# A change to a kernel

A Trainium2 kernel in raw Bass. Each change is traced through the code before it is run; then its result is given, and at the end why.

## The inputs

From the reference program:

~~~python
D_MODEL = 2048
BATCH = 1
SEQ = 256
DEPTH = 1
CTX_LEN = 256
GRID_W = 64
N_BRANCH = 4
BRANCH_W = D_MODEL // N_BRANCH
GROUP_W = 128
N_GROUPS = BRANCH_W // GROUP_W
N_IN_SLICES = 8
IN_W = N_IN_SLICES * BRANCH_W
POOL_WINDOWS = (2, 4, 8, 16)
CHUNK = 128
CONV_W = 4
LRU_C = 8.0
NA_HEADS = N_GROUPS
NA_HEAD_DIM = GROUP_W
NA_WIN_R = 8
NA_WIN_C = 16
D_FF = -(-(8 * D_MODEL) // (3 * 256)) * 256
EPS = 1e-6
NEG_INF = -1e30
kernel_name = "hybrid_pool_sgu_rglru_natten_gated_merge"
_drawn_inputs = setup_inputs
def setup_inputs(seed: int = 0) -> dict:
    key = jax.random.key(seed)
    ks = jax.random.split(key, 32)
    f32 = jnp.float32
    D = D_MODEL
    def nrm(k, shape, std):
        return jax.random.normal(k, shape, f32) * std
    a_c = jax.random.uniform(ks[21], (DEPTH, 2, BRANCH_W), f32, 0.9, 0.999)
    a_base = a_c ** (1.0 / LRU_C)
    return {
        "x": nrm(ks[0], (BATCH, SEQ, D), 1.0),
        "c": nrm(ks[1], (BATCH, D), 1.0),
        "ctx": nrm(ks[2], (BATCH, CTX_LEN, D), 1.0),
        "c_ctx": nrm(ks[3], (D,), 1.0),
        "w_mod": nrm(ks[4], (DEPTH, D, 6 * D), 0.5 * D ** -0.5),
        "b_mod": nrm(ks[5], (DEPTH, 6 * D), 0.02),
        "g_mix": 1.0 + nrm(ks[6], (DEPTH, D), 0.02),
        "g_ffn": 1.0 + nrm(ks[7], (DEPTH, D), 0.02),
        "g_final": 1.0 + nrm(ks[8], (D,), 0.02),
        "w_in": nrm(ks[9], (DEPTH, D, IN_W), D ** -0.5),
        "w_pool": nrm(ks[10], (DEPTH, N_GROUPS, GROUP_W, GROUP_W), GROUP_W ** -0.5),
        "pool_scale": 1.0 + nrm(ks[11], (DEPTH, BRANCH_W), 0.1),
        "gmlp_ln_g": 1.0 + nrm(ks[12], (DEPTH, BRANCH_W), 0.02),
        "w_sp": nrm(ks[13], (DEPTH, N_GROUPS, CHUNK, CHUNK), CHUNK ** -0.5),
        "b_sp": 1.0 + nrm(ks[14], (DEPTH, N_GROUPS, CHUNK), 0.1),
        "conv_w": nrm(ks[15], (DEPTH, CONV_W, BRANCH_W), CONV_W ** -0.5),
        "conv_b": nrm(ks[16], (DEPTH, BRANCH_W), 0.02),
        "w_rg": nrm(ks[17], (DEPTH, 2, N_GROUPS, GROUP_W, GROUP_W), GROUP_W ** -0.5),
        "b_rg": nrm(ks[18], (DEPTH, 2, BRANCH_W), 0.1),
        "w_ig": nrm(ks[19], (DEPTH, 2, N_GROUPS, GROUP_W, GROUP_W), GROUP_W ** -0.5),
        "b_ig": nrm(ks[20], (DEPTH, 2, BRANCH_W), 0.1),
        "lru_lam": jnp.log(a_base) - jnp.log1p(-a_base),
        "rpb": nrm(ks[22], (DEPTH, NA_HEADS, 2 * NA_WIN_R - 1, 2 * NA_WIN_C - 1), 0.1),
        "w_branch": nrm(ks[23], (DEPTH, N_BRANCH, BRANCH_W, D), BRANCH_W ** -0.5),
        "w_gate": nrm(ks[24], (DEPTH, D, N_BRANCH, D), D ** -0.5),
        "w_out": nrm(ks[25], (DEPTH, D, D), D ** -0.5),
        "w_ffn_gate": nrm(ks[26], (DEPTH, D, D_FF), D ** -0.5),
        "w_ffn_up": nrm(ks[27], (DEPTH, D, D_FF), D ** -0.5),
        "w_ffn_down": nrm(ks[28], (DEPTH, D_FF, D), D_FF ** -0.5),
    }
def setup_inputs(seed=0):
    import zlib
    import numpy as np
    out = dict(_drawn_inputs(seed))
    spreads = {}
    factors = {'g_mix': 5.79,
     'g_ffn': 33.597,
     'g_final': 23.021,
     'pool_scale': 14.576,
     'gmlp_ln_g': 67.16,
     'b_sp': 14.015,
     'b_rg': 23.971,
     'b_ig': 20.673,
     'rpb': 200.0,
     'conv_b': 10.387}
    for name, (base, spread) in spreads.items():
        noise = np.random.default_rng([zlib.crc32(name.encode()), seed]).standard_normal(out[name].shape)
        drawn = base * np.exp(spread * noise) if base else spread * noise
        out[name] = __import__('jax').numpy.asarray(drawn.astype(out[name].dtype))
    for name, factor in factors.items():
        out[name] = (out[name] * factor).astype(out[name].dtype)
    return out
~~~

## The kernel

This version passes the check below. Parts that the changes do not touch are left out, as marked.

~~~python
from contextlib import ExitStack
import numpy as np
import concourse.bass as bass
from concourse import mybir
F32 = mybir.dt.float32
F32R = mybir.dt.float32r
ALU = mybir.AluOpType
ACT = mybir.ActivationFunctionType
AX_X = mybir.AxisListType.X
P = 128
D = 2048
T = 256
KT = D // P
BW = 512
# ... lines 15 to 18 left out
RING = 4
PC = 2 * BW
# ... lines 21 to 45 left out
BLK = NB * 8 + NB * 2
OUT0 = MIX0 + 4 * BLK
FFN0 = OUT0 + 4 * 8
# ... lines 49 to 54 left out
PA_BMOD, PA_GMIX, PA_GFFN = 0, 96, 112
PB_PS, PB_CW, PB_CB, PB_BR, PB_BI, PB_LAM = 0, 4, 20, 24, 32, 40
# ... lines 57 to 65 left out
class Own:
    def __init__(self, eng, sem):
        self.eng, self.sem, self.n, self.i, self.per = eng, sem, 0, None, 0
    def did(self, ins):
        ins.then_inc(self.sem, 1)
        self.n += 1
        return ins
    def wait(self, back=0):
        n = self.n - back
        self.eng.wait_ge(self.sem, n if self.i is None else n + self.i * self.per)
# ... lines 76 to 82 left out
def build(nc, x, c, ctx, c_ctx, w_mod, b_mod, g_mix, g_ffn, g_final, w_in, w_pool, pool_scale,
# ... lines 84 to 86 left out
    with ctxs:
# ... lines 88 to 92 left out
        HI = sb("HI", [P, RING, PC], F32R)
        LO = sb("LO", [P, RING, PC], F32R)
        H = sb("H", [P, 2, KT, 2, T], F32R)
        HX = H[:, 1, :, :, :]
# ... lines 97 to 100 left out
        CST = sb("CST", [P, CST_N])
        IDENT = CST[:, 0:P]
        PA = sb("PA", [P, P])
        PB = sb("PB", [P, PB_N])
        MC1 = sb("MC1", [P, 2 * KT, 2])
        A1 = sb("A1", [P, KT, 2])
        MC2 = sb("MC2", [P, 4 * KT])
        A2 = sb("A2", [P, KT])
        EPSC = sb("EPSC", [P, 1])
        ST = sb("ST", [P, 64])
        LRC = sb("LRC", [P, 8, 8])
        MR = sb("MR", [P, 2, BW])
        ACCM = sb("ACCM", [P, 2, BW])
        ATT = sb("ATT", [P, 8704])
# ... lines 115 to 124 left out
        MG = ATT[:, 4096:8192].rearrange("p (f e) -> p f e", f=4)
# ... lines 126 to 130 left out
        BR = sb("BR", [P, 12896])
        XTOK = BR[:, 0:8192].rearrange("p (s n) -> p s n", s=4)
        MROW = BR[:, 8192:9216]
        RAWX = BR[:, 9216:12288].rearrange("p (s e) -> p s e", s=3)
        CROW = BR[0:2 * KT, 8192:8320]
        SCP = BR[:, 12288:12800].rearrange("p (k n) -> p k n", k=KT)
        PICK = BR[:, 12800:12802]
        LP = BR[:, 0:2080].rearrange("p (g s w) -> p g s w", g=G4, s=2)
        LG = BR[:, 2080:3104]
        RC = BR[:, 2080:3104].rearrange("p (g t) -> p g t", g=G4)
        U = BR[:, 3104:4128].rearrange("p (g t) -> p g t", g=G4)
        V = BR[:, 4128:5152].rearrange("p (s n) -> p s n", s=2)
        ZP = BR[:, 5152:6240].rearrange("p (g w) -> p g w", g=G4)
        Z = BR[:, 6240:7264].rearrange("p (b e) -> p b e", b=2)
        YF = BR[:, 7264:8288].rearrange("p (g t) -> p g t", g=G4)
        PR = BR[:, 6240:8288].rearrange("p (u e) -> p u e", u=4)
        SW = BR[:, 8288:11360].rearrange("p (m n) -> p m n", m=24)
        WSPT = BR[:, 11360:11872].rearrange("p (g n) -> p g n", g=G4)
        LNG = BR[:, 11872:12384]
# ... lines 150 to 156 stand in the diff
        ACCB = BR[:, 10368:11904].rearrange("p (s e) -> p s e", s=3)
        JUNK = ATT[:, 8192:8704]
        TMP = ATT[:, 7168:8192].rearrange("p (s n) -> p s n", s=2)
        DG = ATT[:, 7168:7424].rearrange("p (s n) -> p s n", s=2)
        GROW = (MR[:, 0, :], MR[:, 1, :], ACCM[:, 0, :], ACCM[:, 1, :])
        GROWS = (MR.rearrange("p s e -> p (s e)"), ACCM.rearrange("p s e -> p (s e)"))
        GFB = BR[:, 10368:12416]
# ... lines 164 to 169 stand in the diff
            slot = p % MOD_RING
            extra = (MR.rearrange("p s e -> p (s e)"), ACCM.rearrange("p s e -> p (s e)"), RAW[:, 2, :], RAW[:, 3, :])
            return RAWX[:, slot, :] if slot < 3 else extra[slot - 3]
        def flat(ap):
            return ap.rearrange("p (b e) -> p b e", b=2)
        toeplitz = nc.dram_tensor("toeplitz_rows", [NB * NDR * GRID * PITCH], F32, kind="Internal").ap()
        landed = [sem(f"piece_landed{s}") for s in range(RING)]
        mod1_landed = [sem(f"mod1_landed{s}") for s in range(MOD_RING)]
        keys_landed = [sem(f"keys_landed{s}") for s in range(2)]
        hi_done = sem("hi_done")
        lo_done = sem("lo_done")
        used = sem("piece_used")
        own_a, own_v = sem("act_own"), sem("dve_own")
        S = {}
        def s(name):
            if name not in S:
                S[name] = sem(name)
            return S[name]
# ... lines 188 to 195 left out
        def _(sp):
# ... lines 197 to 206 left out
            def piece(p, j, view, q, col):
                sp.wait_ge(lo_done, p + 1)
                sp.dma_start(RAW[:, j % RING, :].rearrange("p (t n) -> p t n", t=2),
                             view[:, q, :, bass.ds(col, BW)]).then_inc(landed[j % RING], 16)
            sp.dma_start(CROW[0:KT, :], c[0].rearrange("(a n) -> a n", n=P)).then_inc(s("crow_in"), 16)
            sp.dma_start(CROW[KT:2 * KT, :], c_ctx.rearrange("(a n) -> a n", n=P)).then_inc(s("crow_in"), 16)
            sp.dma_start(CST[:, :], cst).then_inc(s("cst_in"), 16)
            tokens = (ctx[0, 0:P, :], ctx[0, P:T, :], x[0, 0:P, :], x[0, P:T, :])
            for k in range(4):
                sp.dma_start(XTOK[:, k, :], tokens[k]).then_inc(s(f"tokens{k}"), 16)
# ... lines 217 to 249 left out
            with sp.Fori(1, FC - 1) as m:
# ... lines 251 to 253 left out
                for j in range(8):
                    sp.wait_ge(lo_done, base + 8 + j + 1)
                    sp.dma_start(RAW[:, j % RING, :].rearrange("p (t n) -> p t n", t=2),
                                 v_fd[:, bass.ds(m * 2 - 2 + j % 2, 1), :, j // 2 * BW:j // 2 * BW + BW])\
                        .then_inc(landed[j % RING], 16)
# ... lines 259 to 277 left out
        def _(pool):
# ... lines 279 to 287 left out
]
            for dst, r0, src in rows:
                n = src.shape[0]
                pool.dma_start(dst[r0:r0 + n, :], src).then_inc(s("rows_in"), 16)
# ... lines 292 to 296 left out
            pool.dma_start(toeplitz.rearrange("(r c m) -> r c m", r=NB * NDR, c=GRID),
                           RP.unsqueeze(1).to_broadcast([NB * NDR, GRID, PITCH])).then_inc(s("toeplitz_out"), 16)
            pool.wait_ge(s("h_free"), 1)
            pool.wait_ge(s("toeplitz_out"), 16)
            for half in range(2):
                for h in range(NB):
                    src = bass.AP(toeplitz.tensor, (h * NDR + 1 - half) * GRID * PITCH + GRID - 1,
                                  [[PITCH - 1, GRID], [GRID * PITCH, 6], [1, GRID]])
                    pool.dma_start(TB[half * GRID:(half + 1) * GRID, h, :, :], src).then_inc(s("tb_in"), 16)
# ... lines 306 to 309 left out
            pool.dma_start(LNG, gmlp_ln_g.to_broadcast([P, BW])).then_inc(s("small_in"), 16)
            pool.dma_start(BSP, b_sp.rearrange("a g n -> a (g n)").to_broadcast([P, BW])).then_inc(s("small_in"), 16)
            pool.dma_start(RC.rearrange("p g t -> p (g t)"), rc.rearrange("(a n) -> a n", a=1).to_broadcast([P, 4 * T]))\
                .then_inc(s("small_in"), 16)
            def mod_group(g, slots, ring, landed):
                for k in range(KT):
                    pool.wait_ge(s("mod_used"), g * KT + (k + 3 - ring))
                    pool.dma_start(slots[:, k % ring, :], w_mod[0, k * P:(k + 1) * P, bass.ds(2 * D + g * BW, BW)])\
                        .then_inc(s(f"{landed}{k % ring}"), 16)
            with pool.Fori(0, EARLY) as g:
                mod_group(g, MR, 2, "mod_landed")
            pool.wait_ge(s("branches_made"), 1)
            with pool.Fori(EARLY, 9) as g:
                mod_group(g, MR4, 4, "mod4_landed")
            for t in range(2):
                pool.dma_start(XM[:, t, :], x[0, t * P:(t + 1) * P, :]).then_inc(s("x_again"), 16)
            with pool.Fori(9, 16) as g:
# ... lines 327 to 333 stand in the diff
        @block.scalar
        def _(act):
            own = Own(act, own_a)
            def key_high(p):
                act.wait_ge(keys_landed[p % 2], 16 * (p // 2 + 1))
                act.wait_ge(used, p + 1)
                act.activation(HI[:, p % RING, :], RAW[:, p % 2, :], ACT.Copy).then_inc(hi_done, 1)
            def high(base4, j):
                act.wait_ge(landed[j % RING], base4 * 16 + 16 * (j // 4 + 1 - 16 // RING))
                act.wait_ge(used, base4 * 4 + j + 1)
                act.activation(HI[:, j % RING, :], RAW[:, j % RING, :], ACT.Copy).then_inc(hi_done, 1)
            act.wait_ge(s("consts_set"), 1)
            act.wait_ge(s("c_turned"), 1)
            act.activation(ST[:, 16:48], ps[:, 6, 0:2 * KT], ACT.Sigmoid).then_inc(s("sigc"), 1)
            def input_context(q):
# ... lines 349 to 352 left out
                for k in (2 * q, 2 * q + 1):
                    i = act.activation(XT[:, 0, k, :], XT[:, 0, k, :], ACT.Identity, scale=A1[:, k, 1:2], bias=MC1[:, k, 1:2])
                i.then_inc(s("hc_float"), 1)
            def input_high(q):
                act.wait_ge(s("hc_float"), q + 1)
                act.wait_ge(s("h_float"), q + 1)
                act.activation(H[:, :, 2 * q:2 * q + 2, 0, :], XT[:, :, 2 * q:2 * q + 2, :], ACT.Copy).then_inc(s("h_hi"), 1)
            for k in range(4):
                act.wait_ge(s(f"tokens{k}"), 16)
                act.activation(ATT[:, k * D:(k + 1) * D], XTOK[:, k, :], ACT.Square, accum_out=ST[:, k:k + 1])\
                    .then_inc(s("ssq"), 1)
            act.wait_ge(s("ssq"), 4)
            act.activation(ST[:, 4:8], ST[:, 0:4], ACT.Sqrt, bias=EPSC[:, 0:1], scale=1.0 / D).then_inc(s("rms"), 1)
            for b in range(0, 16, 2):
                act.wait_ge(s("x_turned"), b + 1)
                act.activation(XT[:, b // 8, b % 4 * 4:b % 4 * 4 + 4, b // 4 % 2 * P:b // 4 % 2 * P + P],
                               ps[:, b % 4, :].rearrange("p (k t) -> p k t", k=4), ACT.Copy).then_inc(s("xt_act"), 1)
            for q in range(4):
# ... lines 371 to 373 left out
                for part in range(2):
# ... lines 375 to 377 left out
                    act.activation(MROW[:, part * BW:(part + 1) * BW], ps[:, 6, :], ACT.Copy).then_inc(s("mrow"), 1)
# ... lines 379 to 386 left out
            def evac_win(n):
                sl = WIN_ORDER[n]
                if sl != S_LRU:
                    act.wait_ge(used, 14 + 4 if n == 0 else 8 * n + 8 + 4)
# ... lines 391 to 399 left out
                elif sl == S_LRU:
                    for g in range(G4):
                        if g < 3:
                            act.wait_ge(s("lru_slice"), g + 1)
                        else:
                            act.wait_ge(used, 8 * n + 8 + 4)
# ... lines 406 to 420 left out
            def gate(f, n, b):
                act.wait_ge(used, f * BLK + (MIX0 + 8 * n + 8 + 4))
# ... lines 423 to 428 left out
                act.activation(flat(S4[:, n, :]), pair(b), ACT.Sigmoid).then_inc(s("gate_read"), 1)
            def straight(w):
# ... lines 431 to 436 left out
                if w == 18:
# ... lines 438 to 440 left out
                    act.activation(LRC[:, 1, :], LRC[:, 0, :], ACT.Exp, scale=-1.0).then_inc(s("explam"), 1)
# ... lines 442 to 445 left out
                if w == 55:
                    act.wait_ge(s("v_stats"), 1)
                    act.activation(ST[:, 32:34], ST[:, 28:32].rearrange("p (t e) -> p t e", e=2)[:, :, 1], ACT.Sqrt,
                                   bias=EPSC[:, 0:1]).then_inc(s("v_std"), 1)
                for half, w0 in enumerate((ATT_A, ATT_B)):
                    if w == w0 + 4:
                        for u in range(4):
                            act.wait_ge(s("row_max"), 4 * half + u + 1)
                            act.activation(PR[:, u, :], ps[:, 4 + u, :], ACT.Exp, bias=ST[:, 8 + u:9 + u],
                                           accum_out=ST[:, 12 + u:13 + u]).then_inc(s("exps"), 1)
                    if w == w0 + 11:
                        for u in range(4):
                            act.wait_ge(s("p_turned"), 4 * half + u + 1)
                            if half:
                                act.wait_ge(s("att_av"), 2)
                            act.activation(PT[:, u // 2, :, u % 2 * P:u % 2 * P + P],
                                           ps[:, 4 + u, :].rearrange("p (j t) -> p j t", j=4), ACT.Copy).then_inc(s("pt"), 1)
                    if w == w0 + 16:
                        for hh in range(2):
                            act.wait_ge(s("att_av"), 2 * half + hh + 1)
                            act.wait_ge(used, 8 * 3 + 8 + 4)
                            act.activation(Y[:, 12 + 2 * half + hh, 0, :], ps[:, 4 + 2 * hh, 0:T], ACT.Copy).then_inc(s("att_hi"), 1)
                if w == SMALL_MM + 4:
                    act.wait_ge(s("pool_mm"), 1)
                    for g in range(G4):
                        act.activation(Y[:, g, 0, :], ps[:, 4 + g // 2, g % 2 * T:g % 2 * T + T], ACT.Copy,
                                       scale=PB[:, PB_PS + g:PB_PS + g + 1]).then_inc(s("pool_hi"), 1)
                if w == SMALL_MM + 5:
                    act.wait_ge(s("sgu_float"), 1)
                    act.activation(Y[:, 4:8, 0, :], YF, ACT.Copy).then_inc(s("sgu_hi"), 1)
                if w == 70:
                    act.wait_ge(s("gelu_arg"), 1)
                    act.activation(S4[:, 3, :], S4[:, 3, :], ACT.Sigmoid, scale=2.0 * (2.0 / np.pi) ** 0.5).then_inc(s("gelu_sig"), 1)
                for g in range(G4):
                    if w == LRU_AT[g] + 4:
                        for d in range(2):
# ... lines 482 to 488 left out
                            act.activation(LT[:, d, 0, :], ps[:, 4 + 2 * d, :], ACT.Sigmoid, bias=PB[:, PB_BR + col:PB_BR + col + 1]).then_inc(s("lru_r"), 1)
                            act.activation(LT[:, d, 1, :], ps[:, 5 + 2 * d, :], ACT.Sigmoid, bias=PB[:, PB_BI + col:PB_BI + col + 1]).then_inc(s("lru_i"), 1)
                    if w == LRU_AT[g] + 5:
                        for d in range(2):
# ... lines 493 to 495 left out
                            act.activation(LT[:, d, 2, :], LT[:, d, 0, :], ACT.Tanh, scale=LRC[:, 6, col:col + 1]).then_inc(s("lru_t"), 1)
                            act.activation(LT[:, d, 3, :], LT[:, d, 0, :], ACT.Exp, scale=LRC[:, 7, col:col + 1]).then_inc(s("lru_e"), 1)
                    if w == LRU_AT[g] + 8:
                        for d in range(2):
                            act.wait_ge(s("lru_w"), 2 * g + d + 1)
                            act.activation(LT[:, d, 2, :], LT[:, d, 2, :], ACT.Sqrt).then_inc(s("lru_s"), 1)
                    if w == LRU_AT[g] + 11:
                        act.wait_ge(s("lru_float"), g + 1)
                        act.activation(Y[:, 8 + g, 0, :], HS, ACT.Copy).then_inc(s("lru_hi"), 1)
                if w in (75, 83, 91, 99):
                    gate(0, (w - 75) // 8, 2 * ((w - 75) // 8 % 2))
            for w in range(16, 104):
                high((WIN0 + w) // 4, w % 4)
                straight(w)
            with act.Fori(1, 4) as f:
                for w in range(BLK):
                    high(f * (BLK // 4) + (MIX0 + w) // 4, w % 4)
# ... lines 513 to 515 left out
                    if w == MG_TURN_AT + 5:
                        act.wait_ge(s("mg_turned"), f)
                        act.activation(MG[:, bass.ds(f - 1, 1), :].rearrange("p o (b e) -> p (o b) e", b=2), pair(6), ACT.Copy)\
                            .then_inc(s("mg_set"), 1)
            def merged(f):
                src = pair(6).rearrange("p b e -> p (b e)") if f == 3 else MG[:, f, :]
                return src.rearrange("p (k t) -> p k t", k=4)
            def merged_high(f):
# ... lines 524 to 527 left out
                act.wait_ge(used, MIX0 + 3 * BLK + 32 + 4)
                act.activation(HX[:, 4 * f:4 * f + 4, 0, :], merged(f), ACT.Copy).then_inc(s("mg_hi"), 1)
            def gate1_rows(half):
                act.wait_ge(s("gate1_spread"), 1)
                act.activation(GROWS[half], pair(4 + 2 * half).rearrange("p b e -> p (b e)"), ACT.Copy).then_inc(s("gate1_rows"), 1)
            def square(n):
                act.wait_ge(s("xm_new"), n + 1)
                for t in range(2):
                    if n or t:
# ... lines 537 to 546 stand in the diff
                for j in range(8):
                    w = 8 * n + j
                    high((OUT0 + 8 * n) // 4, j)
                    if w == 5:
                        merged_high(3)
                    if w in (9, 10):
# ... lines 553 to 581 stand in the diff
                act.wait_ge(s("hid_turned"), m + 1)
                act.activation(hid[:, :, 0, :], pair(2).rearrange("p b (k t) -> p (b k) t", k=2), ACT.Copy).then_inc(s("hid_hi"), 1)
            for w in range(10, 16):
                high(FFN0 // 4, w)
                if w == 11:
                    ffn_gate(0, FFN0 + 7)
            with act.Fori(1, FC - 1) as m:
                base = LOOP0 - 24 + m * 24
                for w in range(24):
                    high((LOOP0 - 24) // 4 + m * 6, w)
# ... lines 592 to 595 left out
            for w in range(32):
                high(PRE0 // 4, w)
# ... lines 598 to 603 left out
            for i in range(8):
                n, t = i // 2, i % 2
                if i == 6:
                    act.activation(ST[:, 63:64], EPSC[:, 0:1], ACT.Sqrt)
# ... lines 608 to 610 left out
                act.activation(JUNK, XM[:, t, n * BW:(n + 1) * BW], ACT.Square,
                               accum_out=ST[:, t * 4 + n:t * 4 + n + 1]).then_inc(s("sqf"), 1)
                if n == 3:
# ... lines 614 to 618 left out
                    act.activation(OTOK[:, 0, t, :], OTOK[:, 0, t, :], ACT.Copy, scale=ST[:, 10 + t:11 + t]).then_inc(s("rows_act"), 1)
        @block.vector
        def _(dve):
            own = Own(dve, own_v)
            tt, ts, stt = dve.tensor_tensor, dve.tensor_scalar, dve.scalar_tensor_tensor
            def key_low(p):
                dve.wait_ge(hi_done, p + 1)
                tt(LO[:, p % RING, :], RAW[:, p % 2, :], HI[:, p % RING, :], ALU.subtract).then_inc(lo_done, 1)
            def low(p, j):
                dve.wait_ge(hi_done, p + 1)
                tt(LO[:, j % RING, :], RAW[:, j % RING, :], HI[:, j % RING, :], ALU.subtract).then_inc(lo_done, 1)
            dve.memset(EPSC[:, :], EPS).then_inc(lo_done, 1)
# ... lines 631 to 638 left out
            own.did(dve.reduce_sum(PICK, IDENT.rearrange("p (g j) -> p j g", g=4)[:, 0:2, :], AX_X)); own.wait()
# ... lines 640 to 646 left out
            def mod1_columns(q, part):
                dve.wait_ge(s("mod1_turned"), 2 * q + part + 1)
                rows = ps[:, 7, 64 + 16 * q + 8 * part:72 + 16 * q + 8 * part].rearrange("p (k w) -> p k w", w=2)
                k0 = (1 - part) * KT + 4 * q
                bias = PA[:, PA_BMOD + k0:PA_BMOD + k0 + 4]
                tt(MC1[:, k0:k0 + 4, :], rows, bias.unsqueeze(2).to_broadcast([P, 4, 2]), ALU.add).then_inc(s("mod1_read"), 1)
# ... lines 653 to 669 left out
            own.did(dve.reciprocal(ST[:, 4:8], ST[:, 4:8])); own.wait()
            for k in range(4):
                ts(XTOK[:, k, :], XTOK[:, k, :], ST[:, 4 + k:5 + k], None, ALU.mult).then_inc(s("rows_scaled"), 1)
# ... lines 673 to 701 left out
            def split_low(hi_sem, n, lo, src, hi_ap, done):
                dve.wait_ge(s(hi_sem), n)
                tt(lo, src, hi_ap, ALU.subtract).then_inc(s(done), 1)
# ... lines 705 to 723 left out
            def straight(w):
# ... lines 725 to 824 left out
                for g in range(G4):
# ... lines 826 to 835 left out
                    if w in (LRU_AT[g] + 9, LRU_AT[g] + 10):
                        for d in (w - LRU_AT[g] - 9,):
# ... lines 838 to 843 left out
                            else:
# ... lines 845 to 847 left out
                                dve.tensor_tensor_scan(R[:, T:2 * T][:, ::-1], EA[:, T:2 * T][:, ::-1], I[:, T:2 * T][:, ::-1],
                                                       R[:, 0:1], ALU.mult, ALU.add).then_inc(s("lru_scan"), 1)
                    if w == LRU_AT[g] + 10:
# ... lines 851 to 853 left out
                        own.did(tt(HS, LT[:, 0, 0, T:2 * T], LT[:, 1, 0, T:2 * T], ALU.add)); own.wait()
                        tt(HS, HS, LG[:, g * T:g * T + T], ALU.mult).then_inc(s("lru_float"), 1)
# ... lines 856 to 873 left out
            def merge(f, n, b):
                dve.wait_ge(used, f * BLK + (MIX0 + 34 + 2 * n + 4))
                dve.wait_ge(s("gate_read"), f * 4 + (n + 1))
                m = flat(MG[:, 3, :])
                if n == 0:
                    if not isinstance(f, int):
                        dve.wait_ge(s("mg_turned"), f)
                    tt(m, pair(b), flat(S4[:, n, :]), ALU.mult).then_inc(s("merge_read"), 1)
                    dve.wait_ge(s("merge_read"), f * 4 + (n + 1))
                    dve.memset(ST[:, 54:55], 0.0).then_inc(s("merge_add"), 1)
                else:
                    tt(flat(S4[:, n, :]), pair(b), flat(S4[:, n, :]), ALU.mult).then_inc(s("merge_read"), 1)
                    dve.wait_ge(s("merge_read"), f * 4 + (n + 1))
                    dve.wait_ge(s("merge_add"), f * 4 + n)
                    tt(m, m, flat(S4[:, n, :]), ALU.add).then_inc(s("merge_add"), 1)
# ... lines 889 to 897 left out
            dve.memset(ONES, 1.0).then_inc(s("branches_made"), 1)
# ... lines 899 to 919 left out
            def a2():
                dve.wait_ge(s("mod_read"), 12)
                stt(A2[:, :], MC2[:, 2 * KT:3 * KT], 1.0, PA[:, PA_GFFN:PA_GFFN + KT], ALU.add, ALU.mult).then_inc(s("a2"), 1)
            def gate1_spread():
                dve.wait_ge(s("mod_read"), 4)
                tt(DIAG, IDENT.unsqueeze(1).to_broadcast([P, KT, P]), MC2[:, 0:KT].unsqueeze(2).to_broadcast([P, KT, P]),
                   ALU.mult).then_inc(s("gate1_diag"), 1)
            def residual(n):
                if n == 0:
                    dve.wait_ge(s("gate1_rows"), 2)
                    dve.wait_ge(s("x_again"), 32)
                dve.wait_ge(used, OUT0 + 8 * n + 8 + 4)
                own.did(tt(TMP, pair(2 * (n % 2)), GROW[n].unsqueeze(1).to_broadcast([P, 2, BW]), ALU.mult)); own.wait()
                xm = XM[:, :, n * BW:(n + 1) * BW]
                tt(xm, xm, TMP, ALU.add).then_inc(s("xm_new"), 1)
            merged_low(0)
            for n in range(4):
                for j in range(8):
                    low(OUT0 + 8 * n + j, j)
# ... lines 939 to 945 left out
                    if 8 * n + j == 17:
                        mod_columns(10, 6)
                    if 8 <= 8 * n + j < 24:
                        mod_tile(11, 8 * n + j - 8, ACCB[:, 0, :])
                    if 8 * n + j == 31:
                        mod_columns(11, 6)
                    if n and j == 3:
                        residual(n - 1)
# ... lines 954 to 987 stand in the diff
            def hidden(m, last):
                dve.wait_ge(used, last + 1 + 4)
                dve.wait_ge(s("ffn_gate_read"), m + 1)
                tt(flat(HD), pair(2), flat(TG), ALU.mult).then_inc(s("hid_float"), 1)
            def hidden_low(m, hid=HID):
                dve.wait_ge(s("hid_hi"), m + 1)
                tt(hid[:, :, 1, :], pair(2).rearrange("p b (k t) -> p (b k) t", k=2), hid[:, :, 0, :], ALU.subtract)\
                    .then_inc(s("hid_lo"), 1)
            def down(m, n, last):
# ... lines 997 to 1003 stand in the diff
            def chunk(m, mod):
                base = LOOP0 - 24 + m * 24
                for w in range(24):
                    low(base + w, w)
                    if mod and w >= 8:
                        mod_tile(m + 11, w - 8, ACCG[:, bass.ds(m - 1, 1), :].rearrange("p o n -> p (o n)"))
                    if w == 3:
                        hidden(m - 1, base - 1)
# ... lines 1012 to 1022 left out
            def gate2_rows(half):
                dve.wait_ge(s("bias_in"), 32)
                dve.wait_ge(s("gate2_spread"), half + 1)
                own.did(tt(GROWS[half], pair(4 + 2 * half).rearrange("p b e -> p (b e)"), GROWS[half], ALU.add))
                own.wait()
                dve.memset(ST[:, 60 + half:61 + half], 0.0).then_inc(s("gate2_rows"), 1)
            def final_add(n):
                acc = ACC[:, n, :].rearrange("p (s e) -> p s e", s=2)
                xm = XM[:, :, n * BW:(n + 1) * BW]
                own.did(tt(acc, acc, GROW[n].unsqueeze(1).to_broadcast([P, 2, BW]), ALU.mult)); own.wait()
                own.did(tt(xm, xm, acc, ALU.add)); own.wait()
            def final_down(n):
                dve.wait_ge(used, PRE0 + 16 + 2 * ENDING.index((FC - 1, n)) + 2 + 4)
                xm = XM[:, :, n * BW:(n + 1) * BW]
                own.did(tt(TMP, pair(4 + 2 * (n % 2)), GROW[n].unsqueeze(1).to_broadcast([P, 2, BW]), ALU.mult)); own.wait()
                tt(xm, xm, TMP, ALU.add).then_inc(s("xf_new"), 1)
# ... lines 1039 to 1066 left out
            def last_rows(t):
                if t == 0:
                    dve.wait_ge(s("last_half"), 1)
                else:
                    dve.wait_ge(used, PRE0 + 32 + 4)
                xm = XM[:, t, 3 * BW:4 * BW]
                own.did(tt(TMP[:, t, :], ps[:, 6 + t, :], GROW[3], ALU.mult)); own.wait()
                tt(xm, xm, TMP[:, t, :], ALU.add).then_inc(s("xf_new"), 1)
                dve.wait_ge(s("xf_new"), 4 + t)
                tt(OTOK[:, 3, t, :], xm, GFB[:, 3 * BW:4 * BW], ALU.mult).then_inc(s("y_new"), 1)
                dve.wait_ge(s("sqf"), 7 + t)
                dve.reduce_sum(ST[:, 8 + t:9 + t], ST[:, 4 * t:4 * t + 4], AX_X).then_inc(s("sum_f"), 1)
                dve.wait_ge(s("rms3"), t + 1)
                dve.reciprocal(ST[:, 10 + t:11 + t], ST[:, 10 + t:11 + t]).then_inc(s("rstd3"), 1)
                dve.wait_ge(s("rstd3"), t + 1)
                dve.wait_ge(s("y_new"), 4 + t)
                for n in (1, 2, 3):
                    ts(OTOK[:, n, t, :], OTOK[:, n, t, :], ST[:, 10 + t:11 + t], None, ALU.mult).then_inc(s("rows_dve"), 1)
# ... lines 1085 to 1087 left out
        def _(pe):
            mm = pe.matmul
            def turn(o, src, start=True):
                n = src.shape[0]
                return mm(o, src, IDENT[0:n, 0:n], start=start, stop=True, is_transpose=True, skip_group_check=True)
            def rows3(o, wh, wl, xh, xl, first, last):
                mm(o, wh, xh, start=first, stop=False, skip_group_check=True)
                mm(o, wh, xl, start=False, stop=False, skip_group_check=True)
                return mm(o, wl, xh, start=False, stop=last, skip_group_check=True)
            def ready(p):
                pe.wait_ge(lo_done, p + 1 + 4)
# ... lines 1099 to 1101 left out
            def piece(p, j, moving, outs, k0, first, last):
                ready(p)
                for t in range(2):
                    xh, xl = moving(k0 + t)
# ... lines 1106 to 1109 left out
            def piece_rows(p, j, lhs, outs, k0, first, last):
                ready(p)
                for t in range(2):
                    wh, wl = HI[:, j % RING, t * BW:(t + 1) * BW], LO[:, j % RING, t * BW:(t + 1) * BW]
                    for q, o in enumerate(outs):
                        xh, xl = lhs(k0 + t, q)
# ... lines 1116 to 1229 left out
            def straight(w):
# ... lines 1231 to 1241 left out
                for half, w0 in enumerate((ATT_A, ATT_B)):
                    if w == w0:
# ... lines 1244 to 1248 left out
                        for u in range(4):
# ... lines 1250 to 1252 left out
                            mm(o[:, T:2 * T], IDENT, TB[:, h, 2 - 2 * t:6 - 2 * t, :], start=False, stop=True,
                               skip_group_check=True).then_inc(s("scores"), 1)
# ... lines 1255 to 1294 left out
            def values_first(p):
                ready(p)
                for t in range(2):
                    wh, wl = HI[:, p % RING, t * BW:(t + 1) * BW], LO[:, p % RING, t * BW:(t + 1) * BW]
# ... lines 1299 to 1303 left out
            def lru_piece(p, j):
# ... lines 1305 to 1310 left out
                i.then_inc(used, 1)
            def pool_first(p):
# ... lines 1313 to 1319 left out
                i.then_inc(used, 1)
            for n, sl in enumerate(WIN_ORDER):
# ... lines 1322 to 1330 left out
                for j in range(8):
                    p = WIN0 + 8 * n + j
                    k0, first, last = 2 * j, j == 0, j == 7
# ... lines 1334 to 1347 left out
            def tokens_of(src):
                return lambda k, q: (src[:, k, 0, q * P:q * P + P], src[:, k, 1, q * P:q * P + P])
# ... lines 1350 to 1382 left out
            with pe.Fori(1, 4) as f:
                base = MIX0 + f * BLK
                for n in range(NB):
# ... lines 1386 to 1389 left out
                    for w in gate_group(base, n):
# ... lines 1391 to 1393 left out
                        if w in MOD_TURN_AT:
                            i = MOD_TURN_AT.index(w) - 1
                            pe.wait_ge(s("mod_read"), f * 3 + (i - 1))
                            mod_turn(f * 3 + (i - 1), ACCB[:, i % 3, :], 4)
                for n in range(NB):
                    if n < 2:
                        pe.wait_ge(s("gate_read"), f * 4 + (3 + n))
                    else:
                        pe.wait_ge(s("merge_read"), f * 4 + (n - 1))
                    branch_group(base, n)
            def gate1_spread():
                pe.wait_ge(s("gate1_diag"), 1)
                pe.wait_ge(s("mg_lo"), 4)
                pe.wait_ge(s("mod_read"), 10)
# ... lines 1408 to 1434 stand in the diff
                    if 8 * n + j == 2:
                        pe.wait_ge(s("mg_set"), 4)
                        merged_turn(3)
                    if 8 * n + j == 6:
                        gate1_spread()
                    if 8 * n + j == 12:
# ... lines 1441 to 1459 stand in the diff
                    piece_rows(p + j, 2 * i + j, tokens_of(hid), row_banks(4 + 2 * (n % 2)), 2 * j, first and j == 0, last and j == 1)
            def hidden_turn(m):
                pe.wait_ge(s("hid_float"), m + 1)
                for k in range(4):
                    for t in range(2):
                        i = turn(ps[:, 2 + k // 2, k % 2 * T + t * P:k % 2 * T + t * P + P],
                                 HD[:, t * BW + k * P:t * BW + (k + 1) * P], start=k % 2 + t == 0)
                i.then_inc(s("hid_turned"), 1)
            def gate_pieces(m, base):
                pe.wait_ge(s("ffn_gate_read"), m)
                for j in range(8):
                    piece_rows(base + j, j, tokens_of(HX), row_banks(0), 2 * j, j == 0, j == 7)
                    if j == 1:
                        hidden_turn(m - 1)
            def up_pieces(m, base):
                pe.wait_ge(s("hid_lo"), m)
                for j in range(8):
                    piece_rows(base + j, j, tokens_of(HX), row_banks(2), 2 * j, j == 0, j == 7)
# ... lines 1478 to 1486 left out
            pe.wait_ge(s("mod_used"), 16 * KT + 2)
# ... lines 1488 to 1493 left out
            def ending_half(i, q):
                m, n = ENDING[i]
                hid = HIDL if m == FC - 1 else HID
                for j in range(2):
                    p = PRE0 + 16 + 2 * i + j
                    ready(p)
                    for t in range(2):
                        k, slot = 2 * j + t, (2 * i + j) % RING
                        xh, xl = tokens_of(hid)(k, q)
                        wh, wl = HI[:, slot, t * BW:(t + 1) * BW], LO[:, slot, t * BW:(t + 1) * BW]
                        d = rows3(ps[:, 6 + q, :], xh, xl, wh, wl, i == 6 and k == 0, i == 7 and k == 3)
                    if q:
                        d.then_inc(used, 1)
# ... lines 1507 to 1552 left out
~~~

## The check

Each version is built for the chip and then run in the instruction-level simulator with its race detector on. The run must end, and the outputs must be finite and agree with the reference within bounds. A version can fail by a data race, a semaphore race, a deadlock, NaN or inf, wrong values, a read of memory that it has not written, or a refusal by the build. The simulator fills memory that was never written with NaN and refuses most reads of bytes that still belong to an earlier tile.

## Change 1, to the kernel above

~~~diff
--- before.py
+++ after.py
@@ -150,7 +150,7 @@
         BSP = BR[:, 12384:12896]
         HS = BR[:, 11360:11616]
         XM = BR[:, 0:4096].rearrange("p (s n) -> p s n", s=2)
-        XMT = BR[:, 4096:8192].rearrange("p (k t) -> p k t", k=KT)
+        HF = BR[:, 4096:8192].rearrange("p (k t) -> p k t", k=KT)
         DIAG = BR[:, 4096:6144].rearrange("p (k n) -> p k n", k=KT)
         ACCG = BR[:, 4096:6144].rearrange("p (m n) -> p m n", m=4)
         MR4 = BR[:, 8192:10240].rearrange("p (s e) -> p s e", s=4)
@@ -164,6 +164,15 @@
         ONES = BR[:, 10240:10240 + P]
         OTOK = ATT[:, 0:4096].rearrange("p (n s e) -> p n s e", n=4, s=2)
         ps = ctxs.enter_context(nc.psum_tensor("ps", [P, 8, BW], F32))
+        def h2_unit(u):
+            if u < 8:
+                q, half = u % 4, slice(u // 4 * P, u // 4 * P + P)
+                ins = [ps[:, 4 + 2 * (u // 4) + k // 4, k % 4 * P:k % 4 * P + P] for k in (2 * q, 2 * q + 1)]
+            else:
+                q, half = u - 4, slice(0, T)
+                both_halves = ps[:, 4:8, :].rearrange("p (h b) e -> p h b e", h=2)
+                ins = [both_halves[:, :, k // 4, k % 4 * P:k % 4 * P + P] for k in (2 * q - 8, 2 * q - 7)]
+            return q, half, ins
         def pair(b):
             return ps[:, b:b + 2, :]
         def mod_raw(p):
@@ -327,7 +336,7 @@
                 mod_group(g, MR4, 4, "mod4_landed")
             pool.wait_ge(s("mod_read"), 12)
             pool.dma_start(GFB, g_final.rearrange("(a n) -> a n", a=1).to_broadcast([P, D])).then_inc(s("gfb_in"), 16)
-            pool.wait_ge(s("xm_new"), 4)
+            pool.wait_ge(s("xm_new"), 5)
             for half in range(2):
                 pool.dma_start(GROWS[half], b_mod[:, 5 * D + half * 2 * BW:5 * D + (half + 1) * 2 * BW].to_broadcast([P, 2 * BW]))\
                     .then_inc(s("bias_in"), 16)
@@ -537,10 +546,6 @@
                         act.wait_ge(s("sq"), 2 * n + t)
                     act.activation(JUNK, XM[:, t, n * BW:(n + 1) * BW], ACT.Square,
                                    accum_out=ST[:, 16 + 4 * t + n:17 + 4 * t + n]).then_inc(s("sq"), 1)
-            def x_columns(n):
-                act.wait_ge(s("xm_turned"), n + 1)
-                act.activation(XMT[:, 4 * n:4 * n + 4, :].rearrange("p k t -> p (k t)"),
-                               pair(4 + 2 * (n % 2)).rearrange("p b e -> p (b e)"), ACT.Copy).then_inc(s("xmt_set"), 1)
             for f in range(3):
                 merged_high(f)
             for n in range(4):
@@ -553,29 +558,45 @@
                         gate1_rows(w - 9)
                     if n and j == 6:
                         square(n - 1)
-                    if n and j == 7:
-                        x_columns(n - 1)
+            def square_last(t):
+                act.wait_ge(s("xm_new"), 4 + t)
+                act.wait_ge(s("sq"), 6 + t)
+                act.activation(JUNK, XM[:, t, 3 * BW:4 * BW], ACT.Square, accum_out=ST[:, 19 + 4 * t:20 + 4 * t]).then_inc(s("sq"), 1)
+            def root(t):
+                act.wait_ge(s("sum_2"), t + 1)
+                act.activation(ST[:, 24 + t:25 + t], ST[:, 24 + t:25 + t], ACT.Sqrt, bias=EPSC[:, 0:1], scale=1.0 / D)\
+                    .then_inc(s("rms2"), 1)
+            def h2_high(u):
+                q, half, ins = h2_unit(u)
+                act.wait_ge(s("h2_turned"), u + 1 if u < 8 else u + 5)
+                k = 2 * q
+                dst = HF[:, k, half] if u < 8 else HF[:, k, :].rearrange("p (h t) -> p h t", h=2)
+                act.activation(dst, ins[0], ACT.Identity, scale=A2[:, k:k + 1], bias=MC2[:, KT + k:KT + k + 1]).then_inc(s("h2_even"), 1)
+                act.wait_ge(s("h2_even"), u + 1)
+                act.wait_ge(s("h2_odd"), u + 1)
+                act.activation(HX[:, k:k + 2, 0, half], HF[:, k:k + 2, half], ACT.Copy).then_inc(s("h2_hi"), 1)
             high(FFN0 // 4, 0)
             high(FFN0 // 4, 1)
             act.activation(ST[:, 62:63], EPSC[:, 0:1], ACT.Sqrt)
-            square(3)
-            act.wait_ge(s("sum_2"), 1)
-            act.activation(ST[:, 24:26], ST[:, 24:26], ACT.Sqrt, bias=EPSC[:, 0:1], scale=1.0 / D).then_inc(s("rms2"), 1)
-            for q in range(8):
-                b = MG[:, q // 2, q % 2 * 512:q % 2 * 512 + 512]
-                act.wait_ge(s("h2_scaled"), q + 1)
-                for t in range(2):
-                    k = 2 * q + t
-                    i = act.activation(b[:, t * T:t * T + T], b[:, t * T:t * T + T], ACT.Identity, bias=MC2[:, KT + k:KT + k + 1])
-                i.then_inc(s("h2_float"), 1)
-                act.wait_ge(s("h2_float"), q + 1)
-                act.activation(HX[:, 2 * q:2 * q + 2, 0, :], flat(b), ACT.Copy).then_inc(s("h2_hi"), 1)
-                high(FFN0 // 4, q + 2)
+            square_last(0)
+            root(0)
+            high(FFN0 // 4, 2)
+            act.wait_ge(s("a2"), 1)
+            h2_high(0)
+            high(FFN0 // 4, 3)
+            h2_high(1)
+            h2_high(2)
+            square_last(1)
+            h2_high(3)
+            root(1)
+            h2_high(4)
+            h2_high(5)
+            for w in range(4, 10):
+                high(FFN0 // 4, w)
+                h2_high(w + 2)
             def ffn_gate(m, last):
                 act.wait_ge(used, last + 1 + 4)
-                if isinstance(m, int) and m == 0:
-                    act.wait_ge(s("h2_lo"), 8)
-                else:
+                if not (isinstance(m, int) and m == 0):
                     act.wait_ge(s("ffn_gate_read"), m)
                 act.activation(flat(SG), pair(0), ACT.Sigmoid).then_inc(s("ffn_sig"), 1)
             def hidden_high(m, hid=HID):
@@ -954,34 +975,60 @@
                     if n == 2 and j >= 4:
                         dve.memset(ACC[:, j - 4, :], 0.0).then_inc(s("down_read"), 1)
             a2()
+            dve.wait_ge(s("a2"), 1)
+            def last_scaled(t):
+                if t == 0:
+                    dve.wait_ge(s("out_half"), 1)
+                else:
+                    dve.wait_ge(used, OUT0 + 32 + 4)
+                own.did(tt(TMP[:, t, :], ps[:, 2 + t, :], GROW[3], ALU.mult))
+            def last_added(t):
+                own.wait()
+                xm = XM[:, t, 3 * BW:4 * BW]
+                tt(xm, xm, TMP[:, t, :], ALU.add).then_inc(s("xm_new"), 1)
+            def squares_summed(t):
+                dve.wait_ge(s("sq"), 7 + t)
+                dve.reduce_sum(ST[:, 24 + t:25 + t], ST[:, 16 + 4 * t:20 + 4 * t], AX_X).then_inc(s("sum_2"), 1)
+            def rstd_diagonal(t):
+                dve.wait_ge(s("rms2"), t + 1)
+                own.did(dve.reciprocal(ST[:, 24 + t:25 + t], ST[:, 24 + t:25 + t])); own.wait()
+                ts(DG[:, t, :], IDENT, ST[:, 24 + t:25 + t], None, ALU.mult).then_inc(s("rstd_diag"), 1)
+            def h2_odd(u):
+                q, half, ins = h2_unit(u)
+                dve.wait_ge(s("h2_turned"), u + 1 if u < 8 else u + 5)
+                k = 2 * q + 1
+                dst = HF[:, k, half] if u < 8 else HF[:, k, :].rearrange("p (h t) -> p h t", h=2)
+                ts(dst, ins[1], A2[:, k:k + 1], MC2[:, KT + k:KT + k + 1], ALU.mult, ALU.add).then_inc(s("h2_odd"), 1)
+            def h2_low(u):
+                q, half, ins = h2_unit(u)
+                split_low("h2_hi", u + 1, HX[:, 2 * q:2 * q + 2, 1, half], HF[:, 2 * q:2 * q + 2, half], HX[:, 2 * q:2 * q + 2, 0, half], "h2_lo")
             low(FFN0, 0)
             low(FFN0 + 1, 1)
-            residual(3)
-            dve.wait_ge(s("a2"), 1)
-            dve.wait_ge(s("sq"), 8)
-            dve.reduce_sum(ST[:, 24:26], ST[:, 16:24].rearrange("p (t n) -> p t n", t=2), AX_X).then_inc(s("sum_2"), 1)
-            dve.wait_ge(s("xm_turned"), 4)
-            own.did(dve.tensor_copy(XMT[:, 12:16, :].rearrange("p k t -> p (k t)"), pair(6).rearrange("p b e -> p (b e)")))
-            dve.wait_ge(s("rms2"), 1)
-            own.did(dve.reciprocal(ST[:, 24:26], ST[:, 24:26])); own.wait()
-            tt(DG, IDENT.unsqueeze(1).to_broadcast([P, 2, P]), ST[:, 24:26].unsqueeze(2).to_broadcast([P, 2, P]),
-               ALU.mult).then_inc(s("rstd_diag"), 1)
-            dve.wait_ge(s("xmt_set"), 3)
-            dve.wait_ge(s("rstd_spread"), 1)
-            RSTD = ps[:, 4, 0:T]
-            def h2_low(q):
-                split_low("h2_hi", q + 1, HX[:, 2 * q:2 * q + 2, 1, :], flat(MG[:, q // 2, q % 2 * 512:q % 2 * 512 + 512]),
-                          HX[:, 2 * q:2 * q + 2, 0, :], "h2_lo")
-            for q in range(8):
-                for t in range(2):
-                    k = 2 * q + t
-                    i = stt(MG[:, q // 2, (q % 2 * 2 + t) * T:(q % 2 * 2 + t + 1) * T], XMT[:, k, :], A2[:, k:k + 1], RSTD,
-                            ALU.mult, ALU.mult)
-                i.then_inc(s("h2_scaled"), 1)
-                if q:
-                    h2_low(q - 1)
-                    low(FFN0 + q + 1, q + 1)
-            h2_low(7)
+            last_scaled(0)
+            last_added(0)
+            squares_summed(0)
+            rstd_diagonal(0)
+            h2_odd(0)
+            low(FFN0 + 2, 2)
+            h2_low(0)
+            h2_odd(1)
+            h2_odd(2)
+            last_scaled(1)
+            h2_low(1)
+            last_added(1)
+            h2_low(2)
+            h2_odd(3)
+            low(FFN0 + 3, 3)
+            squares_summed(1)
+            h2_low(3)
+            rstd_diagonal(1)
+            for u in (4, 5):
+                h2_odd(u)
+                h2_low(u)
+            for w in range(4, 10):
+                h2_odd(w + 2)
+                low(FFN0 + w, w)
+                h2_low(w + 2)
             def ffn_gated(m):
                 dve.wait_ge(s("ffn_sig"), m + 1)
                 tt(flat(TG), pair(0), flat(SG), ALU.mult).then_inc(s("ffn_gate_read"), 1)
@@ -997,7 +1044,7 @@
                 dve.wait_ge(used, last + 1 + 4)
                 dve.wait_ge(s("down_read"), m * 4 + (n + 1))
                 tt(flat(ACC[:, n, :]), pair(4 + 2 * (n % 2)), flat(ACC[:, n, :]), ALU.add).then_inc(s("down_read"), 1)
-            for w in range(9, 16):
+            for w in range(10, 16):
                 low(FFN0 + w, w)
                 if w == 12:
                     ffn_gated(0)
@@ -1408,27 +1455,34 @@
                 for n in range(4):
                     i = mm(ps[:, 4 + n, :], ONES, DIAG[:, 4 * n:4 * n + 4, :], start=True, stop=True)
                 i.then_inc(s("gate1_spread"), 1)
-            def xm_turn(n):
-                pe.wait_ge(s("xm_new"), n + 1)
-                if n < 2:
-                    pe.wait_ge(s("gate1_rows"), 2)
+            def row_pass(p, j, lhs, q, o, k0, first, last):
+                ready(p)
+                for t in range(2):
+                    wh, wl = HI[:, j % RING, t * BW:(t + 1) * BW], LO[:, j % RING, t * BW:(t + 1) * BW]
+                    xh, xl = lhs(k0 + t, q)
+                    i = rows3(o, xh, xl, wh, wl, first and t == 0, last and t == 1)
+                if q:
+                    i.then_inc(used, 1)
+                return i
+            def h2_turn(half, k0):
+                if k0 == 0:
+                    pe.wait_ge(s("rstd_diag"), half + 1)
+                    if half == 0:
+                        pe.wait_ge(s("mod_read"), 12)
                 else:
-                    pe.wait_ge(s("xmt_set"), n - 1)
-                if n == 1:
-                    pe.wait_ge(s("mod_read"), 11)
-                if n == 3:
-                    pe.wait_ge(s("mod_read"), 12)
-                for k in range(4):
-                    for t in range(2):
-                        i = turn(ps[:, 4 + 2 * (n % 2) + k // 2, k % 2 * T + t * P:k % 2 * T + t * P + P],
-                                 XM[:, t, (4 * n + k) * P:(4 * n + k + 1) * P], start=k % 2 + t == 0)
-                i.then_inc(s("xm_turned"), 1)
+                    pe.wait_ge(s("h2_lo"), 4 + 4 * half)
+                for k in range(8):
+                    a = (k0 + k) * P
+                    i = mm(ps[:, 4 + 2 * half + k // 4, k % 4 * P:k % 4 * P + P], XM[:, half, a:a + P], DG[:, half, :],
+                           start=k % 4 == 0, stop=True, skip_group_check=True)
+                    if k % 2:
+                        i.then_inc(s("h2_turned"), 1)
             for n in range(4):
                 if n < 2:
                     pe.wait_ge(s("merge_read"), 15 + n)
                 else:
                     pe.wait_ge(s("xm_new"), n - 1)
-                for j in range(8):
+                for j in range(8 if n < 3 else 6):
                     if n == 0 and j % 2 == 0:
                         pe.wait_ge(s("mg_lo"), j // 2 + 1)
                     piece_rows(OUT0 + 8 * n + j, j, tokens_of(HX), row_banks(2 * (n % 2)), 2 * j, j == 0, j == 7)
@@ -1441,19 +1495,28 @@
                         pe.wait_ge(s("gate1_rows"), 2)
                         mod_turn(10, ACCB[:, 2, :], 6)
                     if 8 * n + j == 27:
-                        pe.wait_ge(s("xmt_set"), 2)
+                        pe.wait_ge(s("mod_read"), 11)
                         mod_turn(11, ACCB[:, 0, :], 6)
-                    if n and j == 3:
-                        xm_turn(n - 1)
-            xm_turn(3)
-            pe.wait_ge(s("xmt_set"), 3)
-            pe.wait_ge(s("rstd_diag"), 1)
-            mm(ps[:, 4, 0:T], ONES, DG, start=True, stop=True).then_inc(s("rstd_spread"), 1)
-            for w in range(16):
+            for q in range(2):
+                for j in (6, 7):
+                    i = row_pass(OUT0 + 24 + j, j, tokens_of(HX), q, ps[:, 2 + q, :], 2 * j, False, j == 7)
+                if q == 0:
+                    i.then_inc(s("out_half"), 1)
+            h2_turn(0, 0)
+            for q in range(2):
+                for w in range(4):
+                    pe.wait_ge(s("h2_lo"), 4 * q + w + 1)
+                    row_pass(FFN0 + w, w, tokens_of(HX), q, ps[:, q, :], 2 * w, w == 0, False)
+                    if q and w == 0:
+                        h2_turn(0, 8)
+                if q == 0:
+                    h2_turn(1, 0)
+            h2_turn(1, 8)
+            for w in range(4, 16):
                 if w < 8:
-                    pe.wait_ge(s("h2_lo"), w + 1)
-                if w == 0:
-                    pe.wait_ge(s("xm_new"), 4)
+                    pe.wait_ge(s("h2_lo"), w + 5)
+                if w == 8:
+                    pe.wait_ge(s("xm_new"), 5)
                 piece_rows(FFN0 + w, w, tokens_of(HX), row_banks(2 * (w // 8)), w % 8 * 2, w % 8 == 0, w % 8 == 7)
             def down_group(p, i, n, hid=HID, first=True, last=True):
                 for j in range(2):
~~~

### Trace

1. The hunks, in order.
- `XMT` becomes `HF`, the same `BR[:, 4096:8192]`, shared in time with `DIAG` and `ACCG`.
- New `h2_unit(u)`: banks 4 to 7, units 0 to 11.
- Pool: the wait before the bias DMAs into `GROWS` goes from `xm_new` 4 to 5.
- ACT: `x_columns` is removed. `square_last`, `root` and `h2_high` are added, the order of `high` changes, and the `h2_lo` wait of `ffn_gate(0)` goes.
- DVE: `residual(3)` is split by token half; `rstd_diagonal` and `h2_odd` are new and `h2_low` is rewritten; the later `low` loop starts at 10.
- PE: `xm_turn` and the `rstd_spread` matmul go; `row_pass` and `h2_turn` come. Pieces OUT 30, 31 and FFN 0 to 3 run in two token passes.

2. Is the new arithmetic right? `mm(..., XM[:, half, a:a + P], DG[:, half, :])` gives `XM.T @ diag(rstd)`: features on partitions, tokens on columns, scaled by rstd. ACT and DVE then apply A2 and the `MC2[:, KT + k]` shift. The old code formed x * A2 * rstd + shift. The values agree. Both operands are views of `BR` and `ATT`, used with fp32 `IDENT` and `ONES` in the old code, and the output is 128 columns in one bank.

3. Accumulate bits: `start=k % 4 == 0`. For k=0, bank 4 has its bits cleared; k=1, 2, 3 write disjoint columns whose bits are clear and so overwrite, as the Trainium skill's PSUM page states. k=4 does the same in bank 5. For half 1 the banks are 6 and 7. `row_pass` starts bank q only at w=0, t=0; w=1 to 7 add. OUT pieces 30 and 31 pass `first` as False. The sums are complete.

4. Unit to turn count. PE order is `h2_turn(0,0)` (counts 1 to 4), `h2_turn(1,0)` (5 to 8), `h2_turn(0,8)` (9 to 12), `h2_turn(1,8)` (13 to 16). Units 0 to 7 wait `u + 1`. Unit 8 waits 13, which covers count 9 (bank 4) and 13 (bank 6); unit 11 waits 16. Unit 8 has q=4, k local 0 and 1; unit 11 has q=7, k local 6, 7, bank index 1, columns 256 and 384. The `[P, 2, 128]` input matches `HF[:, k, :]` split as h=2.

5. Bank reuse. `h2_turn(0,8)` waits `h2_lo` 4 and `h2_turn(1,8)` waits 8. `h2_low(u)` waits `h2_hi` u+1, and ACT issues that copy after `h2_even` and `h2_odd` u+1, so both PSUM readers of units 0 to 3 (or 0 to 7) have ended. Banks 4 to 7 earlier held `gate1_spread` and bank 6 the mod turns: PE waits `gate1_rows` 2 before `mod_turn(10, ...)`, `mod_read` 11 before `mod_turn(11, ...)` and `mod_read` 12 in `h2_turn(0,0)`. Closed.

6. Can PE write a bank while others read it? After count 1, ACT reads columns 0:128 and DVE reads 128:256 of bank 4 while PE may write columns 256:512. No byte is shared. The Trainium skill's PSUM page says such same-bank accesses collide on silicon, reads against reads included. Nothing here orders them. Whether the simulator reports this for disjoint columns is not settled by the code. The printed `mod1_columns` uses separate column groups of bank 7 per part, which hints that column-disjoint use is already present, but its PE side is left out. This remains open as a risk.

7. `xm_new`: residuals 0 to 2 give 3, `last_added(0)` 4, `last_added(1)` 5. `square_last(t)` waits `4 + t`; pool and the w=8 use of banks 2, 3 wait 5. `GROW[3]` is last read by `last_scaled(1)`, whose completion `own.wait()` precedes the fifth increment. PE's earlier `xm_new` n-1 waits are unchanged. `sq`: 6 after three squares, then 7, 8; the accumulators 19 and 23 lie inside `16 + 4t : 20 + 4t`.

8. Does `DG` clash with `TMP`? `DG` is ATT 7168:7424, inside `TMP[:, 0, :]` (7168:7680). `DG[:, 0]` is written after `rms2`, which follows `sq` 7 and so `xm_new` 4, the last reader of `TMP[:, 0]`. `last_scaled(1)` writes 7680:8192 only. `DG[:, 1]` is 7296:7424, disjoint from what PE reads for half 0. The spaces stay apart.

9. `HX` overwrite. `h2_high(0)` waits `h2_turned` 1, which PE issues after both q passes of OUT 30 and 31. Matmuls complete in program order by the Trainium skill's TensorE page, so no reader remains. `HF` against `DIAG`: ACT made both `gate1_rows` after `gate1_spread`, and DVE waited for them in `residual(0)`. `ACCG` is first written in `chunk`, after DVE's last `h2_low`, which waited `h2_hi` 12.

10. Deadlock, start. Pieces FFN 0 to 3 need `used` up to OUT 31, met before `h2_turn(0,0)`. PE's out passes need only OUT pieces. `out_half` frees `last_scaled(0)`; then `xm_new` 4, `sq` 7, `sum_2` 1, `rms2` 1, `rstd_diag` 1, turned 1 to 4. ACT does high 2, unit 0, high 3, units 1, 2; DVE has issued odd 0, 1, 2 before `last_scaled(1)`, which waits OUT 31 used, already ahead of the turns. `last_added(1)` follows `h2_low(1)` (needs `h2_hi` 2). ACT then squares, DVE does odd 3 after `h2_low(2)`, ACT does unit 3 and `root(1)`. No cycle.

11. Deadlock, middle. PE q=0, w=3 needs `h2_lo` 4 and `low(FFN0 + 3, 3)`, both before `rstd_diagonal(1)` finishes. Then turned 5 to 8, units 4, 5. PE q=1, w=0 needs `h2_lo` 5 and frees slot 0 for `high(4)`. w=1 needs 6 and frees slot 1 for `high(5)`. Iteration 4 makes unit 6, so w=2 runs; iteration 5 makes unit 7, `h2_lo` 8, so w=3 and `h2_turn(1,8)` run; iteration 6's unit 8 waits for 13 and gets it.

12. Deadlock, end. `high(8)` needs piece 4 used; PE w=4 waits `h2_lo` 9, from unit 8 in iteration 6. `high(9)` needs piece 5, `h2_lo` 10, from iteration 7. Iteration 9 makes unit 11, `h2_lo` 12, which PE w=7 waits for (`w + 5`). The loops from 10 follow on both engines with no piece skipped.

13. FFN banks: bank 0 was read by `residual(2)`, whose `xm_new` 3 lies before `rstd_diag` 1 on DVE and through `square(2)` on ACT. The `ffn_gate(0)` wait that went protected values in `MG`; these now live in `HF`, and `used` for FFN0+7 still follows `h2_lo` 12 through PE. Where `SG` lies is left out, but PE's last read of `DG` and DVE's `TMP` reads are before that too.

14. Operands: `ts` takes two fp32 `[P, 1]` scalars and one PSUM input. ACT takes a PSUM input with scale and bias pointers. Both are legal.

15. Counts, slots, overwrites and order all close. The riskiest access is the read of banks 4 to 7 by units while PE fills other columns; byte order is closed by `h2_turned` and the `h2_lo` 4 and 8 waits, and only bank-level strictness would break it. The forecast is that the version passes, with a PSUM bank conflict as the main alternative.

Verdict before the run: it passes the check (chance of passing: 77 in 100).

### Result

The version failed with a data race.

~~~text
PsumBankConflict: PSUM bank conflict (core 0): DVE READ(ps) and the earlier PE WRITE(ps) both use PSUM bank 4, partitions 0-31, and nothing orders them: the earlier instruction is PE instruction #4159 and engine DVE is only synchronized with PE instructions through #4157.
Prior Instruction I-8547 :  PE Matmult out=[dt.float32@ps_set+2432:[[4096, 128], [1, 128]]] in=[dt.float32@ATT_set+7168:[[8704, 128], [1, 128]], dt.float32@BR_set+384:[[12896, 128], [1, 128]]] start_tensor_calc=False stop_tensor_calc=True tile_size=(128, 128) tile_position=(0, 0)  update:S[h2_turned]++1
Current Instruction I-4234 : DVE TensorScalarPtr wait:S[h2_turned]>=1 out=[dt.float32@BR_set+4352:[[12896, 128], [1, 128]]] in=[dt.float32@ps_set+2176:[[4096, 128], [1, 128]], dt.float32@A2_set+1:[[16, 128], [1, 1]], dt.float32@MC2_set+17:[[64, 128], [1, 1]]] op0=AluOpType.mult reverse0=False op1=AluOpType.add reverse1=False apply_transpose=False is_tensor_scalar_addr=False is_scalar_tensor_tensor=False is_tensor_tensor_scan=False negate_second_output=False  update:S[h2_odd]++1
~~~

## Trying a fix

Step 6 found this fault. DVE's `h2_odd(0)` reads bank 4 (`ps`+2176) after count 1, while PE #4159 writes `ps`+2432. Readers must await every turn of their half; even and odd features need separate banks so ACT and DVE reads stay apart too.

~~~diff
--- before.py
+++ after.py
@@ -168,9 +168,8 @@
             if u < 8:
                 q, half = u % 4, slice(u // 4 * P, u // 4 * P + P)
-                ins = [ps[:, 4 + 2 * (u // 4) + k // 4, k % 4 * P:k % 4 * P + P] for k in (2 * q, 2 * q + 1)]
+                ins = [ps[:, 4 + u // 4 + 2 * odd, q * P:q * P + P] for odd in range(2)]
             else:
                 q, half = u - 4, slice(0, T)
-                both_halves = ps[:, 4:8, :].rearrange("p (h b) e -> p h b e", h=2)
-                ins = [both_halves[:, :, k // 4, k % 4 * P:k % 4 * P + P] for k in (2 * q - 8, 2 * q - 7)]
+                ins = [ps[:, 4 + 2 * odd:6 + 2 * odd, (q - 4) * P:(q - 4) * P + P] for odd in range(2)]
             return q, half, ins
         def pair(b):
@@ -569,5 +568,5 @@
             def h2_high(u):
                 q, half, ins = h2_unit(u)
-                act.wait_ge(s("h2_turned"), u + 1 if u < 8 else u + 5)
+                act.wait_ge(s("h2_turned"), 4 << (u // 4))
                 k = 2 * q
                 dst = HF[:, k, half] if u < 8 else HF[:, k, :].rearrange("p (h t) -> p h t", h=2)
@@ -996,5 +995,5 @@
             def h2_odd(u):
                 q, half, ins = h2_unit(u)
-                dve.wait_ge(s("h2_turned"), u + 1 if u < 8 else u + 5)
+                dve.wait_ge(s("h2_turned"), 4 << (u // 4))
                 k = 2 * q + 1
                 dst = HF[:, k, half] if u < 8 else HF[:, k, :].rearrange("p (h t) -> p h t", h=2)
@@ -1474,6 +1473,6 @@
                 for k in range(8):
                     a = (k0 + k) * P
-                    i = mm(ps[:, 4 + 2 * half + k // 4, k % 4 * P:k % 4 * P + P], XM[:, half, a:a + P], DG[:, half, :],
-                           start=k % 4 == 0, stop=True, skip_group_check=True)
+                    i = mm(ps[:, 4 + half + 2 * (k % 2), k // 2 * P:k // 2 * P + P], XM[:, half, a:a + P], DG[:, half, :],
+                           start=k < 2, stop=True, skip_group_check=True)
                     if k % 2:
                         i.then_inc(s("h2_turned"), 1)
~~~

Half 0 uses banks 4 and 6, half 1 banks 5 and 7; ACT reads 4 and 5, DVE 6 and 7. Waits of 4, 8 and 16 cover whole turns, and `h2_lo` 4 and 8 guard reuse. No turn needs a unit that waits for it, and `start=k < 2` clears each bank once. The remaining risk is a hidden race in the reordered passes or a left-out alias. Chance of passing: 84 in 100.

The patched version passed the check.

The run confirms that the rearranged banks and the waits of 4, 8 and 16 satisfy the check; it tested no hunk alone, and the version was not run on a chip. The fault is cured. Given up is the reading of early units while the same `h2_turn` call still runs. "every turn of their half" overstates the need: in the failing layout count 2 already ended the writes of `h2_turn(0, 0)` to bank 4, and the patched waits of 4 and 8 cover one call of `h2_turn` each, not the later call for the same half.

## Why change 1 failed

The deciding rule is that two engines' accesses to PSUM must be kept in order by bank and 32-partition quadrant, not by address; it is in the message and in the Trainium skill's PSUM page. Before the change `xm_turned` rose once per fill of a bank pair, and each fill had one reading engine. A chip is harmed when the accesses overlap: that page measured `PSUM_COLLISION` and mostly wrong reads, disjoint columns included.

The trace in hindsight. Step 6 found the place and cited the right rule: "Nothing here orders them." It then left it as "a risk", assuming the checker might accept disjoint columns, with `mod1_columns` as a hint although its PE side is not printed. The printed `if k % 2:` with `k // 4` already decided the case.

Step 5 closed bank reuse only. Step 15 said that order closes, which is false by bank, and ranked the conflict as an alternative instead of as the fault.

Step 6 also named a second pair and left it open in the same way: ACT `ins[0]` and DVE `ins[1]` of unit 0, both in bank 4 under the same wait. Likewise unit 8 reads bank 6 and unit 10 reads bank 7 while later matmuls of `h2_turn(1, 8)` can still write them; unit 9 waits for 14, after the last write to bank 6. The message reports none of these pairs; the patched version has none of them. Steps 4 and 11, on counts and on the deadlock in the middle, hold on recount.

To carry over. When a change signals readers part-way through filling a PSUM bank, or gives two engines columns of one bank, check order by bank and 32-partition quadrant; disjoint columns do not make it safe.
